# A change to a kernel

A Trainium2 kernel in Tile. Each change is traced through the code before it is run; then its result is given, and at the end why.

## The inputs

From the reference program:

~~~python
D_MODEL = 1024
BATCH = 1
SEQ = 512
DEPTH = 1
GRID_W = 64
CTX_LEN = 256
EPS = 1e-6
MLA_HEADS = 8
MLA_NOPE = 64
MLA_ROPE = 32
MLA_V_HEAD = 64
MLA_Q_LORA = 384
MLA_KV_LORA = 256
MLA_WIDTH = MLA_HEADS * MLA_V_HEAD
MLA_SCALE = (MLA_NOPE + MLA_ROPE) ** -0.5
ROPE_AXIS_DIM = MLA_ROPE // 2
ROPE_THETA = 10000.0
Q_BLOCK = 128
GLA_HEADS = 4
GLA_HEAD_K = 128
GLA_HEAD_V = 128
GLA_KEY = GLA_HEADS * GLA_HEAD_K
GLA_VALUE = GLA_HEADS * GLA_HEAD_V
GLA_QSCALE = GLA_HEAD_K ** -0.5
GATE_RANK = 16
GATE_NORM = 16.0
GLA_CHUNK = 64
D_FF = 2816
CONV_W = 3
IN_SPLITS = (MLA_Q_LORA, MLA_KV_LORA, MLA_ROPE, GLA_KEY, GLA_KEY, GLA_VALUE, GLA_VALUE, 2 * GATE_RANK, 2 * D_MODEL)
IN_COLS = sum(IN_SPLITS)
kernel_name = "hybrid_mla_gla_convglu_dit"
_drawn_inputs = setup_inputs
def setup_inputs(seed: int = 0) -> dict:
    key = jax.random.key(seed)
    ks = jax.random.split(key, 24)
    f32 = jnp.float32
    def normal(k, shape, s=1.0):
        return s * jax.random.normal(k, shape, f32)
    def dense(k, shape, fan_in, gain=1.0):
        return normal(k, shape, gain * fan_in ** -0.5)
    def norm_gain(k, shape):
        return 1.0 + normal(k, shape, 0.05)
    return {
        "x": normal(ks[0], (BATCH, SEQ, D_MODEL)),
        "c": normal(ks[1], (BATCH, D_MODEL)),
        "ctx": normal(ks[2], (BATCH, CTX_LEN, D_MODEL)),
        "c_ctx": normal(ks[3], (D_MODEL,)),
        "w_ada": dense(ks[4], (DEPTH, D_MODEL, 6 * D_MODEL), D_MODEL, 0.5),
        "b_ada": normal(ks[5], (DEPTH, 6 * D_MODEL), 0.01),
        "norm1_g": norm_gain(ks[6], (DEPTH, D_MODEL)),
        "w_in": dense(ks[7], (DEPTH, D_MODEL, IN_COLS), D_MODEL),
        "q_norm_g": norm_gain(ks[8], (DEPTH, MLA_Q_LORA)),
        "w_uq": dense(ks[9], (DEPTH, MLA_Q_LORA, MLA_HEADS * (MLA_NOPE + MLA_ROPE)), MLA_Q_LORA),
        "kv_norm_g": norm_gain(ks[10], (DEPTH, MLA_KV_LORA)),
        "w_ukv": dense(ks[11], (DEPTH, MLA_KV_LORA, MLA_HEADS * (MLA_NOPE + MLA_V_HEAD)), MLA_KV_LORA),
        "gla_w_decay": dense(ks[12], (DEPTH, 2, GATE_RANK, GLA_KEY), GATE_RANK),
        "gla_b_decay": normal(ks[13], (DEPTH, 2, GLA_KEY), 0.1),
        "gla_norm_g": norm_gain(ks[14], (DEPTH, GLA_HEAD_V)),
        "w_br_mla": dense(ks[15], (DEPTH, MLA_WIDTH, D_MODEL), MLA_WIDTH),
        "w_br_gla": dense(ks[16], (DEPTH, GLA_VALUE, D_MODEL), GLA_VALUE),
        "w_out": dense(ks[17], (DEPTH, D_MODEL, D_MODEL), D_MODEL),
        "norm2_g": norm_gain(ks[18], (DEPTH, D_MODEL)),
        "w_up": dense(ks[19], (DEPTH, D_MODEL, 2 * D_FF), D_MODEL),
        "conv_w": dense(ks[20], (DEPTH, CONV_W, CONV_W, D_FF), CONV_W * CONV_W),
        "conv_b": normal(ks[21], (DEPTH, D_FF), 0.01),
        "w_down": dense(ks[22], (DEPTH, D_FF, D_MODEL), D_FF),
        "final_g": norm_gain(ks[23], (D_MODEL,)),
    }
def setup_inputs(seed=0):
    import zlib
    import numpy as np
    out = dict(_drawn_inputs(seed))
    spreads = {}
    factors = {'ctx': 3.775,
     'c_ctx': 3.183,
     'b_ada': 5.415,
     'norm1_g': 4.866,
     'q_norm_g': 8.0,
     'w_uq': 4.111,
     'kv_norm_g': 8.0,
     'gla_w_decay': 3.211,
     'gla_b_decay': 8.0,
     'gla_norm_g': 8.0,
     'norm2_g': 3.533,
     'conv_b': 43.178}
    for name, (base, spread) in spreads.items():
        noise = np.random.default_rng([zlib.crc32(name.encode()), seed]).standard_normal(out[name].shape)
        drawn = base * np.exp(spread * noise) if base else spread * noise
        out[name] = jnp.asarray(drawn.astype(out[name].dtype))
    for name, factor in factors.items():
        out[name] = (out[name] * factor).astype(out[name].dtype)
    return out
~~~

## The kernel

This version passes the check below. Parts that the changes do not touch are left out, as marked.

~~~python
from contextlib import ExitStack
import numpy as np
import concourse.bass as bass
import concourse.tile as tile
from concourse import mybir
from concourse._compat import with_exitstack
F32 = mybir.dt.float32
F32R = mybir.dt.float32r
I32 = mybir.dt.int32
AF = mybir.ActivationFunctionType
ALU = mybir.AluOpType
AX = mybir.AxisListType
T = 512
C = 256
D = 1024
KT = 8
NH = 8
# ... lines 18 to 23 stand in the diff
CQ, CKV, CKR, CGQ, CGK, CGV, CGR, CLOW, CGA, CGB = (
    0, 384, 640, 672, 1184, 1696, 2208, 2720, 2752, 3776)
ROWS = [("c", 8), ("c_ctx", 8), ("norm1_g", 8), ("b_ada", 48), ("q_norm_g", 3), ("kv_norm_g", 2),
        ("gla_norm_g", 1), ("gla_b_decay", 8), ("norm2_g", 8), ("conv_b", 22)]
ROW0 = {}
_r = 0
for _n, _k in ROWS:
    ROW0[_n] = _r
    _r += _k
NROWS = _r
NROW1 = ROW0["q_norm_g"]
def _constants():
# ... lines 36 to 46 left out
    ac = (t % 64).astype(np.float32)[:, None] * inv
    cos = np.concatenate([np.cos(ar), np.cos(ar), np.cos(ac), np.cos(ac)], 1).astype(np.float32)
    sin = np.concatenate([-np.sin(ar), np.sin(ar), -np.sin(ac), np.sin(ac)], 1).astype(np.float32)
# ... lines 50 to 58 left out
def block_kernel(ctx: ExitStack, tc: tile.TileContext, p, out):
    nc = tc.nc
    pinned, behind = set(), {}
    class Engine:
        def __init__(self, name, eng):
            self.name, self.eng = name, eng
        def __getattr__(self, op):
            fn = getattr(self.eng, op)
# ... lines 67 to 73 left out
    V, A, G, PE, SY = (Engine("V", nc.vector), Engine("A", nc.scalar), Engine("G", nc.gpsimd),
                       Engine("PE", nc.tensor), Engine("SY", nc.sync))
    cnt = [0]
    def tl(pool, shape, dt, tag, bufs=None):
        cnt[0] += 1
        kw = {} if bufs is None else {"bufs": bufs}
        return pool.tile(shape, dt, name=f"{tag}_{cnt[0]}", tag=tag, **kw)
    cpool = ctx.enter_context(tc.tile_pool(name="cpool", bufs=1))
    small = ctx.enter_context(tc.tile_pool(name="small", bufs=2))
    s4 = ctx.enter_context(tc.tile_pool(name="s4", bufs=30))
    st = ctx.enter_context(tc.tile_pool(name="st", bufs=4))
    psp = ctx.enter_context(tc.tile_pool(name="psp", bufs=4, space=bass.MemoryType.PSUM))
    A.preload_act_table_set("natural_log_exp_and_others")
    def pb():
        return tl(psp, [128, 512], F32, "pb", 4)
    def p2():
        return tl(psp, [128, 1024], F32, "p2", 2)
    def S4(shape, dt=F32R):
        return tl(s4, shape, dt, "s4")
    def S4f():
        return S4([128, 1024], F32)
    def sm(n, tag, bufs=2):
        return tl(small, [128, n], F32, tag, bufs)
    def raw_tile():
        return tl(st, [128, 1024], F32, "raw", 3)
# ... lines 99 to 102 left out
    def tt(eng, out_, a, b, op):
        return eng.tensor_tensor(out=out_, in0=a, in1=b, op=op)
    def sub(eng, out_, a, b):
        eng.tensor_tensor(out=out_, in0=a, in1=b, op=ALU.subtract)
    def split(hi, lo, src, eng=None):
        A.copy(hi, src)
        sub(eng or G, lo, src, f(hi))
    def mm3(o, sh, sl, mh, ml, first, last):
        PE.matmul(o, lhsT=sh, rhs=mh, start=first, stop=False)
        PE.matmul(o, lhsT=sh, rhs=ml, start=False, stop=False)
        return PE.matmul(o, lhsT=sl, rhs=mh, start=False, stop=last)
    def mm(o, a, b, first=True, last=True):
        PE.matmul(o, lhsT=a, rhs=b, start=first, stop=last)
    def k3(t_, k, n):
        return t_[:, 0:k * n].rearrange("p (k n) -> p k n", k=k)
    def grp(ap, a):
        return ap.rearrange("p (a b) -> p a b", a=a)
    def rep(ap, a):
        return ap.rearrange("p (a b) -> p a b", a=1).broadcast_to([ap.shape[0], a, ap.shape[1]])
    def each(ap, n):
        return ap.rearrange("p (a b) -> p a b", b=1).broadcast_to([ap.shape[0], ap.shape[1], n])
    def rstd(ss, n, inv_n):
        v, r, t = sm(n, f"rv{n}"), sm(n, f"rr{n}"), sm(n, f"rt{n}")
        V.tensor_scalar(out=v, in0=ss, scalar1=inv_n, scalar2=EPS, op0=ALU.mult, op1=ALU.add)
        V.tensor_scalar(out=r.bitcast(I32), in0=v.bitcast(I32), scalar1=-0.5, scalar2=1597463007.0,
                        op0=ALU.mult, op1=ALU.add)
        V.tensor_scalar(out=v, in0=v, scalar1=-0.5, scalar2=None, op0=ALU.mult)
        for _ in range(3):
            if n == 1:
                V.tensor_scalar(out=t, in0=r, scalar1=r, scalar2=v, op0=ALU.mult, op1=ALU.mult)
                V.tensor_scalar(out=r, in0=t, scalar1=1.5, scalar2=r, op0=ALU.add, op1=ALU.mult)
            else:
                tt(V, t, r, r, ALU.mult)
                tt(V, t, t, v, ALU.mult)
                V.scalar_tensor_tensor(out=r, in0=t, scalar=1.5, in1=r, op0=ALU.add, op1=ALU.mult)
        return r
    def rstd_exp(ss, n, inv_n, v=None):
        r, t = sm(n, f"rr{n}"), sm(n, f"rt{n}")
        if v is None:
            v = sm(n, f"rv{n}")
            V.tensor_scalar(out=v, in0=ss, scalar1=-0.5 * inv_n, scalar2=-0.5 * EPS, op0=ALU.mult, op1=ALU.add)
        A.activation(r, v, AF.Ln, scale=-2.0)
        A.activation(r, r, AF.Exp, scale=-0.5)
        if n == 1:
            V.tensor_scalar(out=t, in0=r, scalar1=r, scalar2=v, op0=ALU.mult, op1=ALU.mult)
            V.tensor_scalar(out=r, in0=t, scalar1=1.5, scalar2=r, op0=ALU.add, op1=ALU.mult)
        else:
            tt(V, t, r, r, ALU.mult)
            tt(V, t, t, v, ALU.mult)
            V.scalar_tensor_tensor(out=r, in0=t, scalar=1.5, in1=r, op0=ALU.add, op1=ALU.mult)
# ... lines 153 to 156 left out
    w_brm, w_brg, w_out, w_up, w_down = (view("w_br_mla"), view("w_br_gla"), view("w_out"), view("w_up"),
# ... lines 158 to 163 left out
    def split_w(r, n=1024, eng=None):
        h, l = whl()
        split(h[:, 0:n], l[:, 0:n], r[:, 0:n], eng)
        return h, l
# ... lines 168 to 210 left out
    def mod_small(acc, dst, add_cols, mul_cols):
        ps = pb()
# ... lines 213 to 228 left out
    def mod_bcast(acc, dst):
        ps = pb()
# ... lines 231 to 233 left out
    def mod_begin(tile_, acc=None):
# ... lines 235 to 248 left out
    def proj(w, ps, tokens=lat, n=512):
        wh, wl = k3(w[0], 8, 128), k3(w[1], 8, 128)
        for k in range(KT):
            h_, l_ = tokens(k)
# ... lines 253 to 261 left out
    with tc.tile_pool(name="e1", bufs=1) as e1:
# ... lines 263 to 273 left out
        def load_rows(eng, name, k):
            src = p[name]
            if name == "c_ctx":
                src = src.rearrange("(a b) -> a b", b=128)
            elif name == "gla_b_decay":
                src = src[0].rearrange("x (a b) -> (x a) b", b=128)
            else:
                src = src.rearrange("x (a b) -> (x a) b", b=128)
            r0 = ROW0[name]
            eng.dma_start(out=pk[r0:r0 + k, :] if r0 < NROW1 else pk2[r0 - NROW1:r0 - NROW1 + k, :], in_=src)
# ... lines 284 to 291 left out
        def load_x(t):
            xs[t] = S4([128, 1024], F32)
            src = p["x"][0, t * 128:(t + 1) * 128, :] if t < 4 else p["ctx"][0, (t - 4) * 128:(t - 3) * 128, :]
# ... lines 295 to 317 left out
        def split_wq(k):
            r3 = grp(wq_raw[k], 8)
            h_, l_ = whl()
# ... lines 321 to 334 left out
        def load_misc():
            src = k3(raw_tile(), 8, 128)
# ... lines 337 to 360 left out
        def decay_weights():
# ... lines 362 to 364 left out
            for d in range(2):
                yield
                rw = slice(64 * d, 64 * d + 16)
                G.tensor_copy(wd2[rw, 0, :], r[rw, 0:512])
                yield
                sub(G, wd2[rw, 1, :], r[rw, 0:512], f(wd2[rw, 0, :]))
                for n in range(3):
                    SY.dma_start(out=f(wst)[64 * d + 16 * n:64 * d + 16 * n + 16, 512 * d:512 * d + 512],
# ... lines 373 to 384 left out
        two, single = [p2(), p2()], [pb() for _ in range(4)]
# ... lines 386 to 400 left out
        def factors(j, rows):
            mm(mp[:, 0:4], rows, sel)
            V.tensor_scalar(out=shc[:, j, :], in0=mp[:, 0:2], scalar1=col("b_ada", j), scalar2=None, op0=ALU.add)
            V.tensor_scalar(out=scc[:, j, :], in0=mp[:, 2:4], scalar1=b1sc[:, j:j + 1], scalar2=col("norm1_g", j),
                            op0=ALU.add, op1=ALU.mult)
# ... lines 406 to 412 left out
        def modulated(j, ctx_, t0, n, tp):
# ... lines 414 to 416 left out
            h_, l_ = cxt(j) if ctx_ else lat(j, t0 * 128, n * 128)
            V.tensor_copy(h_, ht[:, 0:128 * n])
            sub(V, l_, ht[:, 0:128 * n], f(h_))
        def kv_w(j, k):
            return [kvw[j // 4][i][:, j % 4, k * 128:(k + 1) * 128] for i in range(2)]
        def kv_latents(j, a, b):
            h_, l_ = lat(j, a, b - a)
            for k in range(2):
                mm3(kb_[k][:, a:b], *kv_w(j, k), h_, l_, j == 0 and a == 0, j == 7)
        def q_latents(j, a, b, k0=0, k1=3):
            h_, l_ = lat(j, a, b - a)
            for k in range(k0, k1):
                ws = slice(k * 128, (k + 1) * 128)
                mm3(qb_[k][:, a:b], wj[j][0][:, ws], wj[j][1][:, ws], h_, l_, j == 0 and a == 0, j == 7)
        def fill(ps, n, width=256):
            for _ in range(n):
                mm(ps[:, 0:width], filler[:, 0:128], filler[:, 0:width])
        pinned |= {"PE", "V", "A", "G", "SY"}
        for name, k in ROWS[0:4]:
            load_rows(A, name, k)
        SY.dma_start(out=cst[:, 0:132], in_=p["consts"][:, 0:132])
# ... lines 438 to 453 left out
        A.activation(se, cc, AF.Exp, scale=-1.0)
        V.tensor_scalar(out=se, in0=se, scalar1=1.0, scalar2=None, op0=ALU.add)
        V.reciprocal(sc_, se)
        tt(V, csilu, cc[:, 0:8], sc_[:, 0:8], ALU.mult)
        V.tensor_copy(cstat[0][:, :, 0], csilu)
        tt(V, cstat[0][:, :, 1], cc[:, 8:16], sc_[:, 8:16], ALU.mult)
        G.tensor_copy(cstat[1][:, :, 2:4], cstat[0][:, :, 0:2])
# ... lines 461 to 464 left out
        for dst, j in ((b1sc, 8), (b2sc, 32)):
            V.tensor_scalar(out=dst, in0=pcol[:, ROW0["b_ada"] + j:ROW0["b_ada"] + j + 8], scalar1=1.0, scalar2=None,
                            op0=ALU.add)
# ... lines 468 to 489 left out
        tp = columns(1, 0, 0, 4)
        kv_latents(0, 256, 512)
        factors(1, rows)
        normalised(3, 256, 1024)
        split_latents(1)
        modulated(1, 0, 0, 4, tp)
        q_latents(0, 256, 512)
        load_ada(2)
        load_w(2)
        load_ada(3)
        load_w(3)
# ... lines 501 to 509 stand in the diff
                load_ada(5)
                load_w(5)
                load_x(4)
                load_x(5)
                SY.dma_start(out=cst[:, 132:NCONST], in_=p["consts"][:, 132:NCONST])
            elif j == 3:
                load_ada(6)
                load_w(6)
                load_ada(7)
                load_w(7)
            elif j == 4:
                for k in range(2):
                    load_wq(k)
                SY.dma_start(out=qtab, in_=p["consts"][:, NCONST:NCONST + 512])
                SY.dma_start(out=kcos[0:64, :], in_=p["consts"][0:64, NCONST + 512:NCONST + 1024])
                SY.dma_start(out=ksin[0:64, :], in_=p["consts"][64:128, NCONST + 512:NCONST + 1024])
                mraw_.append(load_misc())
# ... lines 527 to 534 left out
        for j in range(1, 8):
# ... lines 536 to 542 left out
            elif j == 7:
# ... lines 544 to 564 left out
            if j == 3:
                for _ in range(2):
                    cTh.append(S4([128, 4, 256]))
                    cTl.append(S4([128, 4, 256]))
            elif j == 4:
                rx[2] = rstd_exp(ssc, 2, 1.0 / D)
            elif j == 6:
                split_wq(0)
        pinned.discard("SY")
        def spread(ps, r_, n):
            for t in range(n):
                mm(ps[:, t * 128:(t + 1) * 128], r_[:, t:t + 1].broadcast_to([128, 128]), ident)
# ... lines 577 to 580 left out
        def scaled(v, ss, width):
            V.tensor_scalar(out=v, in0=ss, scalar1=-0.5 / width, scalar2=-0.5 * EPS, op0=ALU.mult, op1=ALU.add)
        kvLh, kvLl, kvC = S4([128, 2, 512]), S4([128, 2, 512]), S4([128, 4, 256])
        def kvl(k, t=None):
            if t is None:
# ... lines 586 to 591 left out
        def misc(i, k0=0, k1=KT):
            tokens, n = ((lat, 512), (cxt, 256))[i]
            for k in range(k0, k1):
                h_, l_ = tokens(k)
                mm3(mps[i], mwh[:, k, :], mwl[:, k, :], h_, l_, k == 0, k == 7)
        def misc_out(i):
            n = (512, 256)[i]
            for d in range(2):
                src = mps[i][64 + 32 * d:96 + 32 * d, :]
                hi = lfs[64 * d:64 * d + 32, 512 * i:512 * i + n]
                A.copy(hi, src)
                sub(V, lfs[64 * d + 32:64 * d + 64, 512 * i:512 * i + n], src, f(hi))
        VV = [S4([128, 1024]) for _ in range(6)]
# ... lines 605 to 608 left out
        def q_mm(h, qp):
            for k in range(3):
                mm3(qp, wqh[k][:, h, :], wql[k][:, h, :], qch[k], qcl[k], k == 0, k == 2)
        def q_table(qp):
            X = tl(e1, [128, 512], F32, "X", 1)
            tt(V, X, qp, qtab, ALU.mult)
            return X
        def q_parts(h, X):
            q2 = S4([128, 2, 512])
            A.copy(q2[:, 0, :], X)
            sub(G if h else V, q2[:, 1, :], X, f(q2[:, 0, :]))
# ... lines 620 to 625 left out
        def keys(pr):
            kp = wide()
            kps[0] = kp
            for (a, b, n) in ((0, 512, 0), (512, 768, 1)):
                for k in range(2):
                    ws = slice(k * 512 + pr * 128, k * 512 + (pr + 1) * 128)
                    mh, ml = kvl(k)[n]
                    mm3(kp[:, a:b], wkv[0][0][:, ws], wkv[0][1][:, ws], mh, ml, k == 0, k == 1)
        def key_parts(i):
            kp = kps[0][64 * i:64 * i + 64, 0:768]
            A.copy(kTh[i][0:64, :], kp)
            sub(V, kTl[i][0:64, :], kp, f(kTh[i][0:64, :]))
        def values(t, ps):
            for k in range(2):
                sh, sl = kvl(k, t)
                mm3(ps, sh, sl, *[w[:, k * 512:(k + 1) * 512] for w in wkv[1]], k == 0, k == 1)
        def values_out(t, ps):
            v4 = VV[t].rearrange("p (r b d) -> p r b d", r=4, b=4)
            p4 = ps.rearrange("p (r i d) -> p r i d", r=4, i=2)
# ... lines 645 to 647 left out
        def scores(h, n):
            i, q2 = h % 2, q2s[h]
            cs = slice(n * 128, (n + 1) * 128)
# ... lines 651 to 677 left out
        def turned(h, s):
            half, kk = divmod(s, 3)
# ... lines 680 to 688 left out
        def weighed(h, s, po, x2_):
            half, kk = divmod(s, 3)
# ... lines 691 to 717 left out
        def between(h, s):
# ... lines 719 to 758 left out
            if h == 7:
                gla_v(*gla_fill[s])
                for _ in range(2 if s else 0):
# ... lines 762 to 766 left out
        qA, qB, qC = S4([128, 2, 512]), S4([128, 2, 512]), S4([128, 2, 512])
# ... lines 768 to 777 left out
        def ctx_latents(a, b):
            for j in range(a, b):
                h_, l_ = cxt(j)
                mm3(cb_[0], *kv_w(j, 0), h_, l_, j == 0, False)
                mm3(cb_[1], *kv_w(j, 1), h_, l_, False, j == 7)
        sk, sq = [EK() for _ in range(2)], []
# ... lines 784 to 790 left out
        sq.append(EK())
# ... lines 792 to 796 left out
        for k in (1, 2):
            sq.append(EK())
            A.activation(sq[k][:, 0:512], qb_[k], AF.Square)
            tt(V, sq[0][:, 0:512], sq[0][:, 0:512], sq[k][:, 0:512], ALU.add)
        q_latent(0)
        rb, kn = EP(), [EP(), EP()]
        A.copy(rb[:, 0:512], sums)
        for k in range(2):
# ... lines 805 to 809 left out
            A.copy(kvLh[:, k, :], kn[k][:, 0:512])
        for k in range(2):
            sub(V, kvLl[:, k, :], kn[k][:, 0:512], f(kvLh[:, k, :]))
# ... lines 813 to 824 left out
        A.copy(rb[:, 0:256], sums[:, 0:256])
# ... lines 826 to 830 left out
        tt(V, rot[0:64, 0:512], mps[0][0:64, :], kcos[0:64, :], ALU.mult)
        for a in (0, 32):
            tt(V, rot2[32 - a:64 - a, 0:512], mps[0][a:a + 32, :], ksin[a:a + 32, :], ALU.mult)
# ... lines 834 to 836 left out
        A.copy(kvC[:, 0:2, :], kc[:, 0:512].rearrange("p (k n) -> p k n", k=2))
        tt(V, qtab, qtab, single[0], ALU.mult)
        sub(V, kvC[:, 2:4, :], kc[:, 0:512].rearrange("p (k n) -> p k n", k=2), f(kvC[:, 0:2, :]))
        misc(1)
        q_out(0, two[1][:, 0:512])
        tt(V, rot[0:64, 0:512], rot[0:64, 0:512], rot2[0:64, 0:512], ALU.add)
        keys(0)
        A.copy(rot[0:64, 512:768], mps[1][0:64, :])
        kTh, kTl = [EK(768, F32R), EK(768, F32R)], [EK(768, F32R), EK(768, F32R)]
        A.copy(kTh[0][64:128, :], rot[0:64, :])
        sub(V, kTl[0][64:128, :], rot[0:64, :], f(kTh[0][64:128, :]))
# ... lines 848 to 876 left out
        pinned.discard("G")
# ... lines 878 to 882 left out
                between(h, s)
                weighed(h, s, po, step)
                step = next_
            pend = (h, po)
        pinned -= {"V", "A"}
        heads_out(*pend)
        gla_v(2)
    def sigmoid(dst, ps):
        A.activation(dst, ps, AF.Exp, scale=-1.0)
        A.activation(dst, dst, AF.Ln, bias=1.0)
        return A.activation(dst, dst, AF.Exp, scale=-1.0)
# ... lines 894 to 900 stand in the diff
        G.memset(smask, 1.0)
        G.memset(grp(smask, 4)[:, :, 0:1], 0.0)
        pinned.discard("G")
        one_c = ones[:, 0:1].broadcast_to([128, 256])
        def E2(tag, n, bufs):
            return tl(eg, [128, 2, n], F32, tag, bufs)
        def w2():
            return tl(eg, [128, 512], F32, "w2", 2)
        key_end = [None]
        def proj_kq(h):
            wk = split_w(load_cols(w_in, CGK + h * 128))
            kp = p2()
# ... lines 913 to 915 left out
            A.copy(gk, kp[:, 0:768])
            wq = split_w(load_cols(w_in, CGQ + h * 128))
            qp = pb()
# ... lines 919 to 922 left out
        def decay(h):
            zp, zc = p2(), [pb(), pb()]
# ... lines 925 to 931 left out
            for t1, t2, z in ((T1, T2, z2), (C1, C2, c2)):
                for d in range(2):
                    bd = col("gla_b_decay", 4 * d + h)
                    A.activation(t1[:, d, :], z[d], AF.Abs, bias=bd)
                    V.tensor_scalar(out=t2[:, d, :], in0=z[d], scalar1=bd, scalar2=0.0, op0=ALU.add, op1=ALU.min)
                A.activation(t1, t1, AF.Exp, scale=-1.0)
                A.activation(t1, t1, AF.Ln, bias=1.0)
                sub(V, t2, t2, t1)
            for t1, t2, m in ((T1, T2, smask), (C1, C2, one_c)):
                V.tensor_tensor_scan(out=t1[:, 0, :], data0=m, data1=t2[:, 0, :], initial=0.0, op0=ALU.mult, op1=ALU.add)
                V.tensor_tensor_scan(out=t1[:, 1, :][:, ::-1], data0=m, data1=t2[:, 1, :][:, ::-1], initial=0.0,
                                     op0=ALU.mult, op1=ALU.add)
            ml = tl(small, [128, 3, 8], F32, "ml", 2)
            for d, (mi, la, tot) in enumerate(((63, 127, 255), (64, 0, 0))):
                B4 = grp(T1[:, d, :], 4)
                V.tensor_copy(ml[:, 0, 4 * d:4 * d + 4], B4[:, :, mi])
                V.tensor_copy(ml[:, 1, 4 * d:4 * d + 4], B4[:, :, la])
                sub(V, grp(T2[:, d, :], 4), B4, B4[:, :, mi:mi + 1].broadcast_to([128, 4, 128]))
                V.tensor_scalar(out=C2[:, d, :], in0=C1[:, d, :], scalar1=C1[:, d, tot:tot + 1], scalar2=-1.0,
                                op0=ALU.subtract, op1=ALU.mult)
            sub(V, ml[:, 2, :], ml[:, 1, :], ml[:, 0, :])
# ... lines 953 to 959 left out
        def apply(kq, dec):
            gk, gq = kq
            T1, T2, C1, C2, ml = dec
            Qp, Qi = S4([128, 2, 512], F32), S4([128, 2, 512], F32)
            tt(G, C1, rep(gk[:, 512:768], 2), C1, ALU.mult)
            tt(V, T2, rep(gk[:, 0:512], 2), T2, ALU.mult)
            tt(V, g8(Qi), g8(T2), each(ml[:, 2, :], 128), ALU.mult)
            tt(V, Qp, rep(gq, 2), T1, ALU.mult)
# ... lines 968 to 971 left out
        def to_tokens(dec, Q):
            T1, T2, C1, C2, ml = dec
            Qp, Qi = Q
            tp, tc_ = p2(), pb()
# ... lines 976 to 978 left out
            V.tensor_copy(C2, grp(tc_, 2))
# ... lines 980 to 982 left out
            A.copy(T1[:, 0, 0:384], tp[:, 0:384])
            A.copy(T1[:, 1, 128:512], tp[:, 640:1024])
            tt(V, g8(Qi), g8(Qp), each(ml[:, 0, :], 128), ALU.mult)
        def states(h, dec):
            T1, T2, C1, C2, ml = dec
            up = p2()
# ... lines 989 to 995 left out
            for d in range(2):
                A.copy(St[:, d, ORDER[d][0], :], up[:, d * 512:d * 512 + 128])
            for n in range(3):
                for d in range(2):
                    t, t_ = ORDER[d][n], ORDER[d][n + 1]
                    V.scalar_tensor_tensor(out=St[:, d, t_, :], in0=St[:, d, t, :], scalar=ml[:, 1, 4 * d + t:4 * d + t + 1],
                                           in1=up[:, d * 512 + (n + 1) * 128:d * 512 + (n + 2) * 128],
                                           op0=ALU.mult, op1=ALU.add)
            return St
        def output(h, dec, Q, St):
            K = dec[1]
            Qp, Qi = Q
            xy = grp(p2(), 4)
            lo_, hi_ = slice(0, 64), slice(64, 128)
            for t in range(4):
                xt = xy[:, t, :]
                c0, c1 = slice(t * 128, t * 128 + 64), slice(t * 128 + 64, t * 128 + 128)
                cs = slice(t * 128, t * 128 + 128)
                mm(grp(xt[hi_, :], 2)[:, :, lo_], K[:, 1, c1], Qp[:, 1, cs])
                mm(xt[lo_, 64:192], K[:, 0, c0], Qp[:, 0, cs])
# ... lines 1016 to 1018 left out
            tt(V, Am.rearrange("p (t b n) -> p t b n", t=4, b=2),
               xy.rearrange("p t (b u n) -> p t b u n", b=2, u=2)[:, :, :, 0, :],
               twice_diag.rearrange("p (t b n) -> p t b n", t=1, b=2).broadcast_to([128, 4, 2, 64]), ALU.mult)
            for hf in range(2):
                rw = slice(64 * hf, 64 * hf + 64)
                V.copy_predicated(grp(Am, 4)[rw, :, rw], below.bitcast(I32).rearrange("p (a b) -> p a b", a=1)[rw]
                                  .broadcast_to([64, 4, 64]), xy[rw, :, 64:128])
            op = pb()
            for t in range(4):
                cs = slice(t * 128, (t + 1) * 128)
                mm(op[:, cs], Qi[:, 0, cs], St[:, 0, t, :], True, False)
                mm(op[:, cs], Qi[:, 1, cs], St[:, 1, t, :], False, False)
                mm(op[:, cs], Am[:, cs], vh(h, t), False, True)
# ... lines 1032 to 1034 left out
            V.tensor_reduce(out=so, in_=grp(on, 4), op=ALU.add, axis=AX.X)
            ro = rstd_exp(so, 4, 1.0 / 128)
            tt(V, grp(on, 4), grp(op, 4), each(ro, 128), ALU.mult)
            return on
        def gate(h):
            wr = split_w(load_cols(w_in, CGR + h * 128))
            rp = pb()
# ... lines 1042 to 1044 left out
            tt(V, gr, rp, gr, ALU.mult)
            return gr
        def gate_out(h, on, gr):
            tp = pb()
            for t in range(4):
                cs = slice(t * 128, (t + 1) * 128)
                PE.transpose(tp[:, cs], on[:, cs], ident)
            V.scalar_tensor_tensor(out=gr, in0=tp, scalar=col("gla_norm_g", 0), in1=gr, op0=ALU.mult, op1=ALU.mult)
            yT[h] = S4([128, 2, 512])
            split(yT[h][:, 0, :], yT[h][:, 1, :], gr, V)
        def merge_mla(j):
            wga = split_w(load_cols(w_in, CGA + j * 128))
            ga = pb()
# ... lines 1058 to 1060 left out
            wbm = split_w(load_cols(w_brm, j * 128, k1=4), 512)
            bm = pb()
            for k in range(4):
                mm3(bm, k3(wbm[0], 4, 128)[:, k, :], k3(wbm[1], 4, 128)[:, k, :], oT[k][:, 0, :], oT[k][:, 1, :], k == 0,
                    k == 3)
            if j % 2 == 0:
                m1[j // 2] = S4([128, 2, 512], F32)
            tt(V, m1[j // 2][:, j % 2, :], bm, sg, ALU.mult)
        dec = decay(0)
        for t in range(3, 6):
            gla_v(t)
            if t > 3:
                mod_begin(S4f)
# ... lines 1074 to 1080 left out
        for h in range(GH):
# ... lines 1082 to 1087 left out
                with tc.issue_after(key_end[0].ins):
                    mod_end()
            else:
                merge_mla(2 * h)
                mod_end()
                mod_begin(S4f)
                merge_mla(2 * h + 1)
            gate_out(h, on, gr)
            if h + 1 < GH:
                Q = apply(kq, dec)
                gr = gate(h + 1)
                to_tokens(dec, Q)
# ... lines 1100 to 1106 stand in the diff
    mg = [None] * 8
    wo = []
    def load_wo(k, tile_=raw_tile):
        r = tile_()
        SY.dma_start(out=r, in_=w_out[:, k, :])
        h_, l_ = S4([128, 1024]), S4([128, 1024])
        split(h_, l_, r, V if k in (5, 7) else G)
        wo.append((h_, l_))
    def up_weights(i):
        return split_w(load_cols(w_up, FF + i * 128)), split_w(load_cols(w_up, i * 128))
    def up_mm(w, ps, a, b):
        for w_, p_ in zip(w, ps):
            wh, wl = k3(w_[0], 8, 128), k3(w_[1], 8, 128)
            for k in range(KT):
                mm3(p_[:, a:b], wh[:, k, :], wl[:, k, :], h2h[k // 2][:, k % 2, a:b], h2l[k // 2][:, k % 2, a:b],
                    k == 0, k == 7)
    with tc.tile_pool(name="emg", bufs=1) as em_:
        def merge_weights(j):
            return (split_w(load_cols(w_in, CGB + j * 128)), split_w(load_cols(w_brg, j * 128, k1=4), 512))
        def mraw():
            return tl(em_, [128, 1024], F32, "xn", 3)
        gsum = p2()
        ahead = merge_weights(0)
        for j in range(8):
            wgb, wbg = ahead
            gb = pb()
# ... lines 1133 to 1135 left out
            bg = pb()
            for k in range(4):
                bg_ = mm3(bg, k3(wbg[0], 4, 128)[:, k, :], k3(wbg[1], 4, 128)[:, k, :], yT[k][:, 0, :], yT[k][:, 1, :], k == 0,
# ... lines 1139 to 1141 left out
            tt(V, sg, bg, sg, ALU.mult)
            tt(V, sg, sg, m1[j // 2][:, j % 2, :], ALU.add)
            mg[j] = S4([128, 2, 512])
            split(mg[j][:, 0, :], mg[j][:, 1, :], sg, V)
# ... lines 1146 to 1149 left out
            with tc.issue_after(load[0].ins):
                if j < 4:
                    mod_part(2048 + j * 256, gsum[:, j * 256:j * 256 + 256], mraw)
                elif j == 4:
                    mod_begin(mraw, p2()[:, 0:256])
            if j == 6:
                m_, gh, gl = mp_tile(), *[tl(em_, [128, 1024], F32R, "xn", 3) for _ in range(2)]
                with tc.issue_after(si.ins):
                    A.copy(m_, begun[7])
                    A.copy(gh, gsum)
                sub(V, gl, gsum, f(gh))
            elif j == 7:
                with tc.issue_after(bg_.ins):
                    mod_fin(7, m_)
                    gp = p2()
                    for half in range(2):
                        hs = slice(half * 512, (half + 1) * 512)
                        total(gp[:, hs], gh[:, hs], gl[:, hs])
                        tt(V, gt1[:, hs], gt1[:, hs], gp[:, hs], ALU.add)
        for k in range(4, 8):
            load_wo(k)
        h2h = [S4([128, 2, 512]) for _ in range(4)]
        h2l = [S4([128, 2, 512]) for _ in range(4)]
        def w_out_norm(t):
            cs = slice(t * 128, (t + 1) * 128)
            mp = p2()
            for k in range(8):
                for half in range(2):
                    hs = slice(half * 512, (half + 1) * 512)
                    mm3(mp[:, hs], mg[k][:, 0, cs], mg[k][:, 1, cs], wo[k][0][:, hs], wo[k][1][:, hs], k == 0, k == 7)
            xn = mraw()
            for half in range(2):
                hs = slice(half * 512, (half + 1) * 512)
                tt(V, xn[:, hs], mp[:, hs], gt1[:, hs], ALU.mult)
# ... lines 1184 to 1189 stand in the diff
        def transposed(t, xn):
            cs = slice(t * 128, (t + 1) * 128)
            for kk in range(2):
                tp = pb()
                for k in range(4):
                    PE.transpose(tp[:, k * 128:(k + 1) * 128], xn[:, (4 * kk + k) * 128:(4 * kk + k + 1) * 128], ident)
                ht = tl(em_, [128, 4, 128], F32, "ht2", 2)
                for k in range(4):
                    kt = 4 * kk + k
                    V.tensor_scalar(out=ht[:, k, :], in0=tp[:, k * 128:(k + 1) * 128], scalar1=modsc2[:, kt:kt + 1],
                                    scalar2=modsh2[:, kt:kt + 1], op0=ALU.mult, op1=ALU.add)
                for k in range(2):
                    split(h2h[2 * kk + k][:, :, cs], h2l[2 * kk + k][:, :, cs], ht[:, 2 * k:2 * k + 2, :], V)
# ... lines 1203 to 1209 left out
        z0 = p2()
        ps0 = [(z0[:, 0:512], z0[:, 512:1024]), (pb(), pb())]
        up_mm(w0[0], ps0[0], 0, 256)
        transposed(2, n0)
        up_mm(w0[1], ps0[1], 0, 256)
        transposed(3, n1)
        w0.append([])
        for c0 in (FF + 256, 256):
            h_, l_ = S4([128, 1024]), S4([128, 1024])
            split(h_, l_, load_cols(w_up, c0))
            w0[2].append((h_, l_))
        z0 = p2()
        ps0.append((z0[:, 0:512], z0[:, 512:1024]))
# ... lines 1223 to 1234 stand in the diff
            def cw(dy, dx):
                n = ((dy + 1) * 3 + dx + 1) * NF + i
                return cwT[:, n:n + 1]
            A.activation(ac, gp, AF.Identity, scale=cw(0, 0), bias=col("conv_b", i))
            g3 = gp.rearrange("p (r c) -> p r c", c=64)
            a3 = ac.rearrange("p (r c) -> p r c", c=64)
            for dy in (-1, 0, 1):
                for dx in (-1, 0, 1):
                    if dy == 0 and dx == 0:
                        continue
                    r0, r1 = max(0, -dy), 8 - max(0, dy)
                    c0, c1 = max(0, -dx), 64 - max(0, dx)
# ... lines 1247 to 1256 stand in the diff
            w = up_weights(i)
            if i in (4, 8, 12, 16):
                part = mod_part(5120 + (i - 4) * 64, mp_tile(), raw_tile)
            ps = (pb(), pb())
            up_mm(w, ps, 0, 512)
# ... lines 1262 to 1301 stand in the diff
                for half in range(2):
                    for n in range(NL):
                        down(NF - NL + n, t, half, wl_[n])
            for i, (a, b) in enumerate(parts):
                if not last:
                    residual(t, a, b, acc[t][i])
                elif i == 0:
                    for n in range(NL):
                        down(NF - NL + n, t, 0, wl_[n])
                    residual(t, a, b, acc[t][0])
                elif i == 1:
                    for n in range(NL):
                        down(NF - NL + n, t, 1, wl_[n], 0, 256)
                    residual(t, a, b, acc[t][1][:, 0:256])
                    residual(t, 768, 1024, acc[t][1][:, 256:512])
                else:
                    cs = slice(t * 128, (t + 1) * 128)
                    rest = pb()[:, 0:256]
                    for n in range(NL):
                        hd, w = hid[NF - NL + n], wl_[n]
                        mm3(rest, hd[:, 0, cs], hd[:, 1, cs], w[0][:, a:b], w[1][:, a:b], n == 0, n == NL - 1)
                    residual(t, a, b, rest)
                if last and i == 2:
                    V.scalar_tensor_tensor(out=o_t[:, a:b], in0=x2[t][:, a:b], scalar=1.0, in1=x2[t][:, a:b], op0=ALU.mult,
                                           op1=ALU.mult, accum_out=ss[:, i:i + 1])
                else:
                    A.activation(o_t[:, a:b], x2[t][:, a:b], AF.Square, accum_out=ss[:, i:i + 1])
                if not last or i == 0:
                    tt(G, x2[t][:, a:b], x2[t][:, a:b], fg[:, a:b], ALU.mult)
            s1 = sm(1, "ssg")
            tt(V, s1, ss[:, 0:1], ss[:, 1:2], ALU.add)
            if last:
                V.tensor_scalar(out=s1, in0=s1, scalar1=-0.5 / D, scalar2=-0.5 * EPS, op0=ALU.mult, op1=ALU.add)
                v = sm(1, "rv1")
                V.scalar_tensor_tensor(out=v, in0=ss[:, 2:3], scalar=-0.5 / D, in1=s1, op0=ALU.mult, op1=ALU.add)
# ... lines 1337 to 1339 left out
            for i in range(2):
                hs = slice(512 * i, 512 * i + 512)
                if last and i == 1:
                    V.scalar_tensor_tensor(out=x2[t][:, hs], in0=x2[t][:, hs], scalar=r2, in1=fg[:, hs], op0=ALU.mult,
                                           op1=ALU.mult)
                elif t == 2:
                    V.tensor_scalar(out=x2[t][:, hs], in0=x2[t][:, hs], scalar1=r2, scalar2=None, op0=ALU.mult)
                else:
                    A.activation(x2[t][:, hs], x2[t][:, hs], AF.Copy, scale=r2)
                (A if last and i == 0 else SY).dma_start(out=out[0, t * 128:(t + 1) * 128, hs], in_=x2[t][:, hs])
TC_KW = {"schedule_with_timeline_sim": True}
_INS = ["x", "c", "ctx", "c_ctx", "w_ada", "b_ada", "norm1_g", "w_in", "q_norm_g", "w_uq", "kv_norm_g", "w_ukv",
        "gla_w_decay", "gla_b_decay", "gla_norm_g", "w_br_mla", "w_br_gla", "w_out", "norm2_g", "w_up", "conv_w",
        "conv_b", "w_down", "final_g"]
# ... lines 1354 to 1360 stand in the diff
        arrays[f"in_{name}_dram"] = a
        args[name] = nc.dram_tensor(f"in_{name}_dram", a.shape, mybir.dt.from_np(a.dtype), kind="ExternalInput").ap()
    out = nc.dram_tensor("out_0_dram", (1, T, D), F32, kind="ExternalOutput").ap()
    with tile.TileContext(nc, **TC_KW) as tc:
        block_kernel(tc, args, out)
    r = run_bass_kernel_spmd(nc, [arrays], core_ids=[0])
    return r.results[0]["out_0_dram"]
~~~

## The check

Each version is built for the chip and then run in the instruction-level simulator with its race detector on. The run must end, and the outputs must be finite and agree with the reference within bounds. A version can fail by a data race, a semaphore race, a deadlock, NaN or inf, wrong values, a read of memory that it has not written, or a refusal by the build. The simulator fills memory that was never written with NaN and refuses most reads of bytes that still belong to an earlier tile. Tile gives a tile its slot at its first write; tiles of one tag take their slots in the order in which the code first writes them, while other ready work may be reordered; a deadlock over slots is found when the kernel is built.

## Change 1, to the kernel above

~~~diff
--- before.py
+++ after.py
@@ -18,6 +18,8 @@
 GH = 4
 FF = 2816
 NF = FF // 128
+NL = 4
+NP = (NF - NL) // 2
 EPS = 1e-6
 ATT_SCALE = 96.0 ** -0.5
 GQ_SCALE = 128.0 ** -0.5
@@ -501,9 +503,9 @@
         def extra_loads(j):
             if j == 1:
                 for name, k in ROWS[4:]:
-                    load_rows(G, name, k)
+                    load_rows(A, name, k)
                 for (dst, a, b) in ((pw[:, 0, :], 0, 128), (pw[0:70, 1, :], 128, 198)):
-                    G.dma_start(out=dst, in_=p["conv_w"][0].rearrange("a b (c d) -> (a b c) d", d=128)[a:b])
+                    A.dma_start(out=dst, in_=p["conv_w"][0].rearrange("a b (c d) -> (a b c) d", d=128)[a:b])
                 load_ada(4)
                 load_w(4)
             elif j == 2:
@@ -894,7 +896,7 @@
     yT = [None] * GH
     m1 = [None] * 4
     gt1 = S4([128, 1024], F32)
-    G.dma_start(out=gt1, in_=p["b_ada"][0:1, 2048:3072].broadcast_to([128, 1024]))
+    SY.dma_start(out=gt1, in_=p["b_ada"][0:1, 2048:3072].broadcast_to([128, 1024]))
     with tc.tile_pool(name="egl", bufs=1) as eg:
         smask = LF[:, 768:1024].bitcast(mybir.dt.bfloat16)
         pinned.add("G")
@@ -1100,7 +1102,11 @@
                 mod_begin(S4f)
                 merge_mla(2 * h + 1)
     behind.clear()
-    emf = ctx.enter_context(tc.tile_pool(name="emf", bufs=1))
+    hbm = ctx.enter_context(tc.tile_pool(name="hbm", bufs=1, space=bass.MemoryType.DRAM))
+    x2_ = [tl(hbm, [128, 1024], F32, f"x2_{t}") for t in range(4)]
+    sums_ = [tl(hbm, [128, 2048], F32, f"ws_{i}") for i in range(NP)]
+    emf_ = tc.tile_pool(name="emf", bufs=1)
+    emf = emf_.__enter__()
     x2 = [tl(emf, [128, 1024], F32, f"x2{t}") for t in range(4)]
     for t in range(4):
         SY.dma_start(out=x2[t], in_=p["x"][0, t * 128:(t + 1) * 128, :])
@@ -1184,6 +1190,7 @@
                 tt(V, x2[t][:, hs], x2[t][:, hs], xn[:, hs], ALU.add)
             s2 = sm(1, "s2")
             A.activation(xn, x2[t], AF.Square, accum_out=s2)
+            A.dma_start(out=x2_[t], in_=x2[t])
             r2 = rstd_exp(s2, 1, 1.0 / D)
             V.tensor_scalar(out=xn, in0=x2[t], scalar1=r2, scalar2=None, op0=ALU.mult)
             return xn
@@ -1223,12 +1230,12 @@
         up_mm(w0[2], ps0[2], 0, 256)
         for i in range(3):
             up_mm(w0[i], ps0[i], 256, 512)
+    emf_.__exit__(None, None, None)
+    kept = ctx.enter_context(tc.tile_pool(name="kept", bufs=1))
+    gt2 = tl(kept, [128, 1024], F32, "gt2")
+    SY.dma_start(out=gt2, in_=p["b_ada"][0:1, 5120:6144].broadcast_to([128, 1024]))
+    first, second, hid, gelu, edge = [], [], {}, [], [None]
     with tc.tile_pool(name="eff", bufs=1) as ef:
-        fg = tl(ef, [128, 1024], F32, "fg")
-        gt2 = tl(ef, [128, 1024], F32, "gt2")
-        G.dma_start(out=gt2, in_=p["b_ada"][0:1, 5120:6144].broadcast_to([128, 1024]))
-        G.dma_start(out=fg, in_=p["final_g"].rearrange("(a b) -> a b", a=1).broadcast_to([128, 1024]))
-        hid, gelu = [], []
         def up_out(i, ps):
             gp, vp = ps
             ac = tl(ef, [128, 512], F32, "ac", 2)
@@ -1247,10 +1254,34 @@
                     V.scalar_tensor_tensor(out=a3[:, r0:r1, c0:c1], in0=g3[:, r0 + dy:r1 + dy, c0 + dx:c1 + dx],
                                            scalar=cw(dy, dx), in1=a3[:, r0:r1, c0:c1], op0=ALU.mult, op1=ALU.add)
             gelu.append(A.activation(ac, ac, AF.Gelu))
-            tt(V, ac, vp, ac, ALU.mult)
-            hd = S4([128, 2, 512])
-            split(hd[:, 0, :], hd[:, 1, :], ac, V)
-            hid.append(hd)
+            if i >= 2 * NP:
+                tt(V, ac, vp, ac, ALU.mult)
+                hid[i] = S4([128, 2, 512])
+                split(hid[i][:, 0, :], hid[i][:, 1, :], ac, V)
+            elif i % 2 == 0:
+                edge[0] = tl(ef, [128, 1280], F32, "edge", 1)
+                z = grp(edge[0], 5)
+                tt(V, z[:, 0::4, :], grp(vp, 2), grp(ac, 2), ALU.mult)
+                sub(V, z[:, 2, :], z[:, 0, :], z[:, 4, :])
+            else:
+                z = grp(edge[0], 5)
+                second.append(tl(kept, [128, 768], F32, "second", NP))
+                q = grp(second[-1], 3)
+                tt(V, q[:, 0::2, :], grp(vp, 2), grp(ac, 2), ALU.mult)
+                tt(V, z[:, 1, :], z[:, 4, :], q[:, 2, :], ALU.add)
+                sub(V, z[:, 3, :], z[:, 1, :], z[:, 0, :])
+                sub(V, q[:, 1, :], q[:, 0, :], z[:, 3, :])
+                first.append((S4([128, 1024]), S4([128, 1024])))
+                split(*first[-1], edge[0][:, 0:1024], V)
+        def weight_sums(n):
+            r = tl(ef, [128, 2048], F32, "ws", 1)
+            b11, b12, b21, b22 = [r[:, 512 * x:512 * x + 512] for x in range(4)]
+            SY.dma_start(out=r.rearrange("p (k n) -> p k n", k=2), in_=w_down[:, 2 * n:2 * n + 2, :])
+            sub(V, b11, b12, b11)
+            sub(V, b12, b22, b12)
+            sub(G, b22, b22, b11)
+            sub(G, b21, b21, b22)
+            return r
         for i in range(3):
             up_out(i, ps0[i])
         for i in range(3, NF):
@@ -1262,40 +1293,119 @@
             up_out(i, ps)
             if i in (5, 9, 13, 17):
                 mod_bcast(part, gt2[:, (i - 5) * 64:(i - 1) * 64])
-        acc = []
-        for t in range(4):
-            if t < 2:
-                z = p2()
-                acc.append([z[:, 0:512], z[:, 512:1024]])
-            else:
-                acc.append([pb(), pb()])
-        def down(k, t, half, w, a=0, n=512):
-            cs, hs = slice(t * 128, (t + 1) * 128), slice(half * 512 + a, half * 512 + a + n)
-            mm3(acc[t][half][:, a:a + n], hid[k][:, 0, cs], hid[k][:, 1, cs], w[0][:, hs], w[1][:, hs], k == 0,
-                k == NF - 1)
+            if i % 2 and (i - 3) // 2 < NP:
+                n = (i - 3) // 2
+                SY.dma_start(out=sums_[n], in_=weight_sums(n))
+    with tc.tile_pool(name="edn", bufs=1) as ed:
+        raws = [0]
+        def raw_():
+            raws[0] += 1
+            return tl(ed, [128, 1024], F32, "rawd", 4) if raws[0] % 2 else raw_tile()
+        def product(ps, hl, c, w, b, start, stop):
+            for t in range(2):
+                cs, bs = slice(c + t * 128, c + t * 128 + 128), slice(b, b + 512)
+                mm3(ps[t], hl[0][:, cs], hl[1][:, cs], w[0][:, bs], w[1][:, bs], start, stop)
+        def halves(z):
+            return [z[:, 0:512], z[:, 512:1024]]
         def load_down(k):
-            r = raw_tile()
+            r = raw_()
             SY.dma_start(out=r, in_=w_down[:, k, :])
             tt(V, r, r, gt2, ALU.mult)
             return r
-        NL = 4
+        p1, p6, p7, p5 = halves(p2()), halves(p2()), [pb(), pb()], [pb(), pb()]
         wl_ = []
         with tc.issue_after(gelu[-1].ins):
             A.preload_act_table_set("natural_log_exp_and_others")
-        for k in range(NF - NL):
-            if k in (8, 10, 12, 14):
-                r = load_down(NF - NL + k // 2 - 4)
+        for n in range(NP):
+            r = raw_()
+            SY.dma_start(out=r[:, 0:512], in_=w_down[:, 2 * n, 0:512])
+            SY.dma_start(out=r[:, 512:1024], in_=sums_[n][:, 1536:2048])
+            wa = split_w(r, eng=V)
+            r = raw_()
+            SY.dma_start(out=r, in_=sums_[n][:, 0:1024])
+            wb = split_w(r, eng=V)
+            a, z = n == 0, n == NP - 1
+            product(p1, first[n], 0, wa, 0, a, z)
+            product(p6, first[n], 768, wa, 512, a, z)
+            product(p7, first[n], 512, wb, 512, a, z)
+            product(p5, first[n], 256, wb, 0, a, z)
+            if n in (2, 4, 6, 8):
+                r = load_down(NF - NL + n // 2 - 1)
                 wl_.append((S4([128, 1024]), S4([128, 1024])))
                 split(*wl_[-1], r)
-            w = split_w(load_down(k))
-            for t in range(4):
-                for half in range(2):
-                    down(k, t, half, w)
+        u1, u2, u7, c22 = halves(S4f()), halves(S4f()), halves(S4f()), halves(S4f())
+        for t in range(2):
+            A.copy(u1[t], p1[t])
+        for t in range(2):
+            tt(V, u2[t], p6[t], u1[t], ALU.add)
+        for t in range(2):
+            tt(V, u7[t], p7[t], u2[t], ALU.add)
+        for t in range(2):
+            tt(V, c22[t], p5[t], u7[t], ALU.add)
+            tt(V, u2[t], p5[t], u2[t], ALU.add)
+        p2_, p4, p3 = halves(p2()), [pb(), pb()], [pb(), pb()]
+        t4 = [None]
+        def back_weights(n):
+            r = raw_()
+            SY.dma_start(out=r, in_=w_down[:, 2 * n + 1, :])
+            w = split_w(r, eng=V)
+            if n % 2 == 0:
+                k = min(2, NP - n)
+                r = raw_()
+                for i in range(k):
+                    SY.dma_start(out=r[:, 512 * i:512 * i + 512], in_=sums_[n + i][:, 1024:1536])
+                t4[0] = split_w(r, 512 * k, V)
+            h_, l_ = S4([128, 768]), S4([128, 768])
+            split(h_, l_, second[n], V)
+            return w, t4[0], (h_, l_)
+        def back(n, which, w):
+            z = n == NP - 1
+            for x in which:
+                if x == 2:
+                    product(p2_, w[2], 0, w[0], 0, n == 0, z)
+                elif x == 4:
+                    product(p4, w[2], 512, w[1], n % 2 * 512, n == 0, z)
+                else:
+                    product(p3, w[2], 256, w[0], 512, n == 0, z)
+        x2 = [S4f() for _ in range(4)]
+        for t in (2, 3, 0, 1):
+            SY.dma_start(out=x2[t], in_=x2_[t])
+        fg = S4f()
+        SY.dma_start(out=fg, in_=p["final_g"].rearrange("(a b) -> a b", a=1).broadcast_to([128, 1024]))
+        bw = []
+        for n in range(NP):
+            bw.append(back_weights(n))
+            if n < NP - 2:
+                back(n, (2, 4, 3), bw[n])
+        for x in (2, 4, 3):
+            for n in (NP - 2, NP - 1):
+                back(n, (x,), bw[n])
+        def gated(t, half, src, plus):
+            hs = slice(512 * half, 512 * half + 512)
+            if src is not None:
+                tt(V, plus, src, plus, ALU.add)
+            tt(V, plus, plus, gt2[:, hs], ALU.mult)
+            tt(V, x2[t][:, hs], x2[t][:, hs], plus, ALU.add)
+        for t in range(2):
+            gated(2 + t, 1, None, c22[t])
+        for t in range(2):
+            gated(t, 0, p2_[t], u1[t])
+        for t in range(2):
+            gated(2 + t, 0, p4[t], u7[t])
+        for t in range(2):
+            gated(t, 1, p3[t], u2[t])
+        acc = []
+        for t in range(4):
+            acc.append(halves(p2()) if t < 2 else [pb(), pb()])
+        def down(k, t, half, w, a=0, n=512):
+            cs, hs = slice(t * 128, (t + 1) * 128), slice(half * 512 + a, half * 512 + a + n)
+            mm3(acc[t][half][:, a:a + n], hid[k][:, 0, cs], hid[k][:, 1, cs], w[0][:, hs], w[1][:, hs], k == NF - NL,
+                k == NF - 1)
         def residual(t, a, b, ps):
             tt(V, x2[t][:, a:b], x2[t][:, a:b], ps, ALU.add)
         for t in range(4):
             last = t == 3
-            o_t = tl(ef, [128, 1024], F32, "ot", 2)
+            o_t = S4f()
             parts = [(0, 512), (512, 768), (768, 1024)] if last else [(0, 512), (512, 1024)]
             ss = sm(len(parts), f"ssf{len(parts)}")
             if not last:
@@ -1354,7 +1464,7 @@
 def kernel(**inputs):
     import concourse.bacc as bacc
     from concourse.bass_utils import run_bass_kernel_spmd
-    nc = bacc.Bacc("TRN2", target_bir_lowering=False, num_devices=1)
+    nc = bacc.Bacc("TRN2", target_bir_lowering=False, num_devices=1, dynamic_dma_scratch_size=1024)
     arrays, args = {}, {}
     for name in _INS + ["consts"]:
         a = _constants() if name == "consts" else np.ascontiguousarray(inputs[name])
~~~

### Trace

1. The hunks in order.
   - Constants: NL = 4, NP = (22-4)//2 = 9.
   - `extra_loads` and gt1: DMAs move from G to A and SY.
   - DRAM pool "hbm": `x2_` (4 tiles of [128,1024]) and `sums_` (9 of [128,2048]). Pool emf becomes a manual enter and exit.
   - `w_out_norm`: x2 is stored to `x2_`.
   - emf is closed, and "kept" holds gt2 and "second" (9 bufs).
   - `up_out`: blocks 0..17 go in pairs into `first` and `second`; blocks 18..21 go into `hid`.
   - `weight_sums` goes through SBUF tag "ws" to DRAM.
   - Down projection: seven products over p2 and pb slots, then `gated`. `acc` and `down` now come afterwards, with start at `k == NF - NL`. fg, x2 and `o_t` are in tag s4.
   - DMA scratch is 1024.

2. Token-side algebra, pair n=0 (i=0,1). `z[:, 0::4, :]` writes groups 0 and 4, A11 and A21. `z[:, 2]` = A11-A21. At i=1, q0=A12 and q2=A22, z1 = A21+A22, z3 = z1-A11, q1 = A12-z3. The split of `edge[0][:, 0:1024]` gives A11 at 0, S1 at 256, S3 at 512 and S2 at 768. All four groups are written before it. The last pair is i=16,17, which gives `first[8]`. Edge has one slot, and its next first write at an even i follows the split's readers.

3. Weight side. b11 becomes T1 = B12-B11, then b12 becomes T3 = B22-B12, b22 becomes T2 = B22-T1, and b21 becomes B21-T2 = -T4. Each subtraction reads its inputs in the right old or new state. The G operands are SBUF float32, so GpSimd is legal here. The store loop has i=3 giving n=0, i=11 giving n=4 and i=19 giving n=8; i=21 gives 9, which is excluded. All nine DRAM tiles are written before the down loop reads them.

4. Do the products pair correctly? `wa` holds B11 and T2, and `wb` holds T1 and T3. p1 = A11·B11, p6 = S2·T2, p7 = S3·T3, p5 = S1·T1. Then u2 = P1+P6, u7 = u2+P7, c22 = u7+P5, u2 = u2+P5. Backward, p2_ = A12·B21, p4 = A22·(-T4), p3 = S4·B22. For n=8, k = min(2,1) = 1 and the offset is `8 % 2 * 512` = 0, inside the 512 split columns. Sums: C11 = u1+p2_, C21 = u7+p4, C12 = u2+p3, C22 = c22. `gated` assigns them to token tiles 0/1 and 2/3 and halves 0/1 accordingly. The values agree.

5. s4 slots. Late in the up phase h2h and h2l hold 8, first 18 and hid 4, total 30 of 30. In the first down loop h2h and h2l are dead, and `wl_` takes 8: 18+4+8 = 30. The four u tiles then wait for entries of `first`, whose readers are earlier matmuls; no cycle. Later: 4 u, 4 hid, 8 wl, 4 x2 and fg make 21, leaving 9 for the back halves at two per n, each released by its products. The last two pairs hold 4. This closes.

6. PSUM. p1 and p6 take the two p2 slots, p7 and p5 the four pb slots. p2_, p4 and p3 follow once the copies and adds have read them. Each product bank is one group with start at n==0. The two float32 halves of a p2 tile are separate 2 KiB banks, so their `first_mm` clears do not meet.

7. Pools. emg closes before `emf_.__exit__`, so the nesting holds. The old x2 tiles have a DMA store to `x2_`, and the new `x2` S4 tiles load it back; Tile orders these through the DRAM tiles. `gt2` is loaded before `mod_bcast` adds to it. The full SBUF sum cannot be formed from the printed lines, while the smaller scratch and closed emf offset the "kept" and "ws" growth.

8. Who writes `acc` now? Formerly `down(k, t, half, w)` for k = 0..17 filled both full 512-column halves of all four token tiles, starting at k == 0. That loop is gone. Only the unchanged tail calls `down`. For t = 0..2 it calls `down(NF - NL + n, t, half, wl_[n])` on each half: k = 18 starts, k = 21 stops, all 512 columns are written, and `residual` reads written bytes.

9. Last token tile, t = 3. At i = 0, half 0 gets 512 columns, which is complete. At i = 1 the code runs `down(NF - NL + n, t, 1, wl_[n], 0, 256)`, so only columns 0..255 of `acc[3][1]` are written. The next lines are `residual(t, a, b, acc[t][1][:, 0:256])` and `residual(t, 768, 1024, acc[t][1][:, 256:512])`.

10. Does anything write columns 256..511 of `acc[3][1]`? In the old code the k = 0..17 matmuls did, and this second residual added that partial sum, with `rest` supplying k = 18..21. In the new code that partial product reaches x2 through `gated(2 + t, 1, None, c22[t])` with t = 1. The pb tile `acc[3][1]` is fresh, and neither `down` with a=0, n=256 nor `rest`, a separate pb tile, touches its upper half. The tail lies between the last two hunks and is unchanged. So VectorE reads 256 columns never written in this tile.

11. What lies there? A pb slot last used by an earlier tile, such as p3 or p4. By the Trainium skill's PSUM page a `first_mm` matmul clears written bits over the bank and not the data, so its start does not supply zeros for the unwritten columns. The bytes still belong to the earlier tile.

12. Forecast. The algebra, slots and bank groups close. The read of `acc[3][1][:, 256:512]` occurs on every schedule, with no writer under that tile. The simulator should refuse it as stale bytes before any output comparison. A build refusal over space stays possible but unsupported.

Verdict before the run: it reads memory that it has not written, or goes out of bounds (chance of passing: 3 in 100).

### Result

The version read memory that it had not written, or went out of bounds.

~~~text
RuntimeError: Attempt to read data for psum tensor pb_1263_7831 (id: 174) accessed memory that's potentially conflicting with
  - pb_1192_7507 (line 82, id: 168)
~~~

## Trying a fix

Step 10 found this fault. The PSUM tiles created from `p3[1]` to `acc[3][1]` carry ids 168 to 174, so `pb_1263` is `acc[3][1]` and `pb_1192` is `p3[1]`. The second residual at `i == 1` has lost its partial sum and must go.

~~~diff
--- before.py
+++ after.py
@@ -1424,5 +1424,4 @@
                         down(NF - NL + n, t, 1, wl_[n], 0, 256)
                     residual(t, a, b, acc[t][1][:, 0:256])
-                    residual(t, 768, 1024, acc[t][1][:, 256:512])
                 else:
                     cs = slice(t * 128, (t + 1) * 128)
~~~

Every remaining read of `acc` covers columns that `down` has written. For token tile 3, columns 768 to 1024 receive blocks 0 to 17 through `c22[1]` and blocks 18 to 21 through `rest`, so no term is lost. The patch adds no tile or space. The remaining risk is a fault hidden behind the refused read: a race reported late, or rounding of the seven-product sums beyond the bounds. The recounted algebra makes wrong values unlikely. Chance of passing: 88 in 100.

The patched version passed the check.

The run confirms that the deleted read was the fault and that nothing else fails the check; the patched version was not run on a chip. The patch cures the fault and gives up no part of the change, and the printed tail has no other `acc` read without a matmul that writes its columns.

## Why change 1 failed

The deciding rule, that the simulator refuses most reads of bytes which still belong to an earlier tile, is the checker's, and the message shows it applied. Before the change the loop over k = 0..17 called `down` with all 512 columns, and that protected the second residual for t = 3.

A chip would be harmed (not run): leftover `p3[1]` values would be added to x2, since the PSUM page's `first_mm` clears bits, not data.

The trace in hindsight. The forecast was right. Steps 8 to 10 decided it: they noted that the removed loop was the only writer of the upper half, and ran the unchanged tail for t = 3. Step 11 left the earlier owner at p3 or p4, which the message narrows to one tile. The algebra of steps 2 to 4 recounts correctly, and the sums of 30 and 21 slots in step 5 add up. Step 7 leaned on left-out lines for space. The first result settles the doubt in step 12 about a build refusal, since the simulator ran.

To carry over. When a change moves a partial sum out of a PSUM accumulator and into another path, check every unchanged reader of that accumulator, column range by column range, for a matmul that still writes it. The specially split last tile needs its own trace.
